# A change to a kernel

A Trainium2 kernel in Tile. Each change is traced through the code before it is run; then its result is given, and at the end why.

## The inputs

From the reference program:

~~~python
D_MODEL = 1024
BATCH = 1
SEQ = 512
DEPTH = 1
EPS = 1e-6
POOL_WINDOWS = (2, 4, 8, 16)
POOL_GROUPS = 4
POOL_WIDTH = D_MODEL // 2
POOL_GROUP_DIM = POOL_WIDTH // POOL_GROUPS
DN_HEADS = 8
DN_HEAD_DIM = 128
DN_WIDTH = DN_HEADS * DN_HEAD_DIM
CONV_WIDTH = 4
CHUNK = 64
PEER_HEADS = 8
N_KEYS = 128
N_EXPERTS = N_KEYS * N_KEYS
PEER_TOPK = 16
PEER_HALF = 128
PEER_QUERY_DIM = 2 * PEER_HALF
PEER_BLOCK = 64
SPLIT_POINTS = (
    POOL_WIDTH,
    POOL_WIDTH + 3 * DN_WIDTH,
    POOL_WIDTH + 4 * DN_WIDTH,
    POOL_WIDTH + 4 * DN_WIDTH + DN_HEADS,
    POOL_WIDTH + 4 * DN_WIDTH + 2 * DN_HEADS,
    POOL_WIDTH + 4 * DN_WIDTH + 2 * DN_HEADS + D_MODEL,
)
IN_COLS = POOL_WIDTH + 4 * DN_WIDTH + 2 * DN_HEADS + 2 * D_MODEL
HEAD_DIM = 64
NSA_HEADS = 8
NSA_KV_HEADS = 2
SWA_HEADS = 8
SWA_KV_HEADS = 2
CMP_BLOCK = 32
CMP_STRIDE = 16
CMP_HIDDEN = 256
SLC_BLOCK = 64
N_SELECT = 16
NSA_WINDOW = 512
SWA_WINDOW = 128
Q_BLOCK = 128
RMS_EPS = 1e-6
NEG = -1e30
def setup_inputs(seed=0):
    out = dict(first_inputs(seed))
    for name, value in second_inputs(seed + 1).items():
        if name != "x":
            out[name + "_2"] = value
    return out
def setup_inputs(seed=0):
    import zlib
    import numpy as np
    out = dict(_drawn_inputs(seed))
    spreads = {}
    factors = {'b_ada_2': 4.03, 'g_post_2': 2.67, 'pe_cmp_k_2': 64.0, 'pe_cmp_v_2': 8.0}
    for name, (base, spread) in spreads.items():
        noise = np.random.default_rng([zlib.crc32(name.encode()), seed]).standard_normal(out[name].shape)
        drawn = base * np.exp(spread * noise) if base else spread * noise
        out[name] = __import__('jax').numpy.asarray(drawn.astype(out[name].dtype))
    for name, factor in factors.items():
        out[name] = (out[name] * factor).astype(out[name].dtype)
    return out
~~~

## The kernel

This version passes the check below. Parts that the changes do not touch are left out, as marked.

~~~python
from contextlib import ExitStack
import numpy as np
import concourse.bass as bass
import concourse.tile as tile
from concourse import mybir
from concourse._compat import with_exitstack
F32 = mybir.dt.float32
F16 = mybir.dt.float16
BF16 = mybir.dt.bfloat16
I32 = mybir.dt.int32
U32 = mybir.dt.uint32
AF = mybir.ActivationFunctionType
ALU = mybir.AluOpType
AX = mybir.AxisListType
PSUM = bass.MemoryType.PSUM
DRAM = bass.MemoryType.DRAM
P = 128
S = 512
D = 1024
KD = 8
NH = 8
# ... lines 22 to 24 left out
PAIRS = [(a, b) for a in range(16) for b in range(16) if (a + 1) * (b + 1) <= 16]
GSC = 16384.0
NPAIR = len(PAIRS)
FIRST = [16, 24, 29, 33, 36, 38, 40, 42, 43, 44, 45, 46, 47, 48, 49, 1000]
PAIR_ROWS = [(0, 1, 16), (1, 1, 8), (2, 1, 5), (3, 1, 4), (4, 1, 3), (5, 3, 2), (8, 8, 1)]
PC = {}
# ... lines 31 to 51 left out
def shape_constants():
    p = np.arange(P)
    c1 = np.zeros((P, NC1), np.float32)
    def put(c, t, name, v):
        o, w = t[name]
        v = np.asarray(v, np.float32)
        c[: v.shape[0], o:o + w] = v.reshape(v.shape[0], w)
# ... lines 59 to 63 left out
    for l in range(7):
        b = 1 << l
        i, j = p[:, None] // b, p[None, :] // b
        lv.append((i % 2 == 1) & (j == i - 1))
# ... lines 68 to 83 left out
    put(c2, C2, "cmp_valid", (np.arange(4)[None] * 128 + p[:, None] >= 31))
    for name, v in (("slope", slopes), ("nslope", -slopes), ("islope", 1 / slopes)):
        put(c2, C2, name, np.broadcast_to(v[None], (P, 8)))
    put(c2, C2, "qs", 0.125 / slopes[np.arange(4)[None] + 4 * (p[:, None] // 64)])
    step = np.append(np.diff([0] + FIRST)[:15], 0)
    c3 = np.concatenate([np.repeat(v, 8) for v in (np.array(FIRST), step, np.arange(16))] + [np.repeat(np.arange(P), 2)])
# ... lines 90 to 98 stand in the diff
GS, GJ, GT = (0,) * 8 + (1, 1, 1, 1), 200, (0, 0)
K0 = 6.0
URGENT = {"d1": (0, 0), "d": (50, 50), "u": (50, 50)}
TK = (1.5, 1.1, 1.0, 0.8)
@with_exitstack
def tile_model(ctx: ExitStack, tc: tile.TileContext, A, out, dbg=None, stop=None):
# ... lines 105 to 109 left out
    V, G, T = nc.vector, nc.gpsimd, nc.tensor
    side = [V]
    act = nc.scalar.activation
    cp = ctx.enter_context(tc.tile_pool(name="consts", bufs=1))
    res = ctx.enter_context(tc.tile_pool(name="resid", bufs=1))
    xp = ctx.enter_context(tc.tile_pool(name="xparts", bufs=1))
    smp = ctx.enter_context(tc.tile_pool(name="small", bufs=2))
    wp = ctx.enter_context(tc.tile_pool(name="wstream", bufs=1))
    banks = {}
    def psum_pools(stack, **sizes):
        banks.clear()
        for name, bufs in sizes.items():
            banks[name] = stack.enter_context(tc.tile_pool(name="ps" + name, bufs=bufs, space=PSUM))
    ps1 = ExitStack()
    psum_pools(ps1, pm=3, pa=4, pt=1)
    drp = ctx.enter_context(tc.tile_pool(name="dram", bufs=1, space=DRAM))
    phase = ExitStack()
    pools = {}
    def slab(name, shape=(P, 512), dt=F32):
        if pools["s"] is None:
            return pools["x"].tile([P, D], F32, tag="ring", name=name, bufs=RING)[:, :512]
        return pools["s"].tile(list(shape), dt, tag="slab", name=name)
    def ptile(name, shape, dt=F32):
        return pools["p"].tile(list(shape), dt, tag="p", name=name)
    def pm(name="pm", shape=(P, 512)):
        return banks["pm"].tile(list(shape), F32, tag="pm", name=name)
    def pa(name="pa", shape=(P, 512)):
        return banks["pa"].tile(list(shape), F32, tag="pa", name=name)
    hT = res.tile([P, KD, S], F32, name="hT")
    for i in range(4):
        nc.sync.dma_start(hT[:, 2 * i:2 * i + 2, :], A["xT"][:, 2 * i:2 * i + 2, :])
    pc = cp.tile([P, NPC], F32, name="pc")
    nc.scalar.dma_start(pc, A["pc"])
    c1 = cp.tile([P, NC1], F32, name="c1")
    nc.sync.dma_start(c1, A["c1"])
    c3 = cp.tile([P, 5 * P], F16, name="c3")
# ... lines 146 to 165 left out
    def pow2(ss, n, nm):
        sb = ss.bitcast(BF16)
        q = "pt" if "pt" in banks else "pm"
        ps = banks[q].tile([P, 1], F32, tag=q, name="ps_ss")
        for u in range(n):
            T.matmul(ps, ones_b, sb[:, 2 * u + 1:2 * u + 2], start=(u == 0), stop=(u == n - 1))
        mi = smp.tile([P, 1], I32, tag="mi", name="mi", bufs=4)
        V.tensor_scalar(mi, ps.bitcast(I32), 1, 0x7F800000, op0=ALU.logical_shift_right, op1=ALU.bitwise_and)
        sc = smp.tile([P, 2], I32, tag="sc" + nm, name="sc" + nm, bufs=(6 if nm == "w" else 1))
        V.tensor_scalar(sc[:, 0:1], mi, -1.0, float(204 << 23), op0=ALU.mult, op1=ALU.add)
        side[0].tensor_scalar(sc[:, 1:2], mi, 1.0, float(50 << 23), op0=ALU.mult, op1=ALU.add)
        f = sc.bitcast(F32)
        return f[:, 0:1], f[:, 1:2]
    seq, place = [], {}
    def plan(key, src, n, kind, group=None, usplit=False):
        place[key] = len(seq)
        seq.append(dict(key=key, src=src, n=n, kind=kind, group=group or key, usplit=usplit))
    plan("ab", A["w_ab"], 320, "split")
    for u in range(26):
        plan(("in", u), A["w_in"][u], 2048, "split")
        if u >= 14:
            plan(("ada", u - 14), A["w_ada"][u - 14], 2048, "raw")
    for u in range(2):
        plan(("pool_up", u), A["w_pool_up"][u], 2048, "split", group="pool_up")
    for u in range(4):
        plan(("dn_up", u), A["w_dn_up"][u], 2048, "split")
# ... lines 192 to 231 stand in the diff
        plan(("in2", u), A["w_in2"][u], 2048, "split")
    for src in range(2):
        plan(("in2", 2 + src), A["w_in2"][2 + src], 2048, "split")
    for u in range(4, 15):
        plan(("in2", u), A["w_in2"][u], 2048, "split")
    for u in range(2):
        plan(("nsa", u), A["w_o_nsa"][u], 2048, "split")
    for u in range(15, 19):
        plan(("in2", u), A["w_in2"][u], 2048, "split")
    for u in range(2):
        plan(("swa", u), A["w_o_swa"][u], 2048, "split")
    for u in range(4):
        plan(("out", u), A["w_out"][u], 2048, "split")
    members = {}
    for e in seq:
# ... lines 247 to 253 stand in the diff
            e = seq[at["load"]]
            e["raw"] = wp.tile([P, 2048], F32, tag="raw", name="raw", bufs=4)
            nc.sync.dma_start(e["raw"][:, :e["n"]], e["src"])
            at["load"] += 1
        if loads:
            return
        def stat():
            e = seq[at["stat"]]
            at["stat"] += 1
            if e["kind"] == "raw":
                return
            m = members[e["group"]]
            j = m.index(e)
            if j == 0:
                gstat[e["group"]] = smp.tile([P, 4], F32, tag="ss", name="ss", bufs=4)
            junk = wp.tile([P, 2048], BF16, tag="junk", name="junk", bufs=1)
            ss = gstat[e["group"]]
            act(junk[:, :e["n"]], e["raw"][:, :e["n"]], AF.Square, accum_out=ss[:, j:j + 1])
            if j == len(m) - 1:
                s, inv = pow2(ss, len(m), "w")
                for x in m:
                    x["s"], x["inv"] = s, inv
        def split_unit():
            e = seq[at["split"]]
            if e["kind"] != "raw":
                n = e["n"]
# ... lines 280 to 286 stand in the diff
                e["sp"] = sp
            at["split"] += 1
        def ahead(k):
            key = seq[at[k]]["key"]
            name = "d1" if key[0] == "d" and (key[1] < R1 or key[1] // 2 in order[1:2]) else key[0]
            p = URGENT.get(name, (0, 0))[k == "split"]
            return tc.high_priority(p) if p else ExitStack()
        while at["stat"] <= min(i + STAT, len(seq) - 1):
# ... lines 295 to 301 stand in the diff
    def need(key):
        i = place[key]
        advance(i)
        e = seq[i]
        assert e["kind"] == "raw" or "sp" in e, key
        return e
    def raw(key):
        e = need(key)
        return e["raw"][:, :e["n"]]
    def descale(e, isx, k=1.0):
        d = smp.tile([P, 1], F32, tag="dsc", name="dsc", bufs=6)
        side[0].tensor_scalar(d, e["inv"], isx, k, op0=ALU.mult, op1=ALU.mult)
        return d
    def mm3(ps, wh, wl, xh, xl, start, stop):
        T.matmul(ps, wh, xh, start=start, stop=False)
        T.matmul(ps, wh, xl, start=False, stop=False)
        T.matmul(ps, wl, xh, start=False, stop=stop)
    def proj3(ps, e, o, x):
        w = e["sp"].rearrange("p a (c k m) -> p a c k m", c=2, k=KD)
        for k in range(KD):
            mm3(ps, w[:, 0, o, k], w[:, 1, o, k], x[k][0], x[k][1], k == 0, k == KD - 1)
    def norm_add(nm, x, w=None, eng=V):
        n = x.shape[-1]
        sq = slab("sq")[:, :n]
        act(sq, x, AF.Square, scale=1.0 if w is None else w)
        if "acc" in nm:
            eng.tensor_tensor(nm["acc"], nm["acc"], sq, op=ALU.add)
        else:
            nm["acc"] = sq
    def norm_cols(nm):
        nt = nm["acc"].shape[-1] // P
        ps = pa("ps_n", (P, 4))
# ... lines 334 to 336 left out
    def rstd_cols(v):
        r = smp.tile([P, 4], F32, tag="rstd", name="rstd", bufs=6)[:, 0:v.shape[-1]]
        act(r, v, AF.Sqrt, bias=epsc, scale=1.0 / D)
        V.reciprocal(r, r)
        return r
    def cols_bcast(r):
        nt = r.shape[-1]
        ps = pa("ps_nb")
        for i in range(nt):
            T.matmul(ps[:, i * P:i * P + P], r[:, i:i + 1].to_broadcast([P, P]), ident, start=True, stop=True)
        return ps[:, 0:nt * P]
    def weight_bound(wcol, n, nm):
        jk = smp.tile([P, 16], F32, tag="wbj", name="wbj", bufs=1)
        ss = smp.tile([P, 4], F32, tag="wbs", name="wbs", bufs=1)
        V.scalar_tensor_tensor(jk[:, :n], wcol, 1.0, wcol, op0=ALU.mult, op1=ALU.mult, accum_out=ss[:, 0:1])
        return pow2(ss, 1, nm)
    def norm3_scale(wname, nm):
        w = pcol(wname)
        s, inv = weight_bound(w, 8, nm)
        sx = cp.tile([P, 3], F32, name="sx" + nm)
        V.tensor_scalar(sx[:, 0:1], s, 1.0 / 32.0, None, op0=ALU.mult)
        V.tensor_scalar(sx[:, 1:2], inv, 32.0, None, op0=ALU.mult)
        ws = cp.tile([P, 8], F32, name="ws" + nm)
        V.tensor_scalar(ws, w, sx[:, 0:1], None, op0=ALU.mult)
        return ws, sx[:, 1:2], (s, inv)
    def norm3(nm, sl, ws, each=None, pool=False):
# ... lines 363 to 384 left out
    pools["s"] = phase.enter_context(tc.tile_pool(name="slab1", bufs=22))
    pools["q"] = phase.enter_context(tc.tile_pool(name="q8", bufs=6))
# ... lines 387 to 391 left out
    ws, isx, _ = norm3_scale("mix_norm_w", "m")
    norm3(nrm, slice(0, S), ws, pool=True)
# ... lines 394 to 396 left out
        ps = pm("ps_in")
# ... lines 398 to 405 left out
    ps = pm("ps_ab")
# ... lines 407 to 420 left out
    def delta_gen(half, q4, k4, v4_):
        h0 = half * 4
        st = None
        yield
        for n in range(NCH):
# ... lines 426 to 429 left out
            cb = lambda t: t[:, n, h0:h0 + 4, None].to_broadcast([P, 4, P])
# ... lines 431 to 435 left out
            for r in range(4):
                g1 = gcol[:, n, h0 + r:h0 + r + 1]
# ... lines 438 to 451 left out
            L = d2
# ... lines 453 to 477 left out
            for l in range(1, 7):
                lm = slab("lm")
                G.tensor_tensor(v4(lm), v4(L), lb(l), op=ALU.mult)
                px = pa("ps_x")
# ... lines 482 to 520 left out
            if n < NCH - 1:
# ... lines 522 to 524 left out
                s2 = slab("st")
# ... lines 526 to 531 left out
                st = s2
# ... lines 533 to 544 left out
        V.scalar_tensor_tensor(ab_[r8], xa_[r8], 0.0, ab_[r8], op0=ALU.max, op1=ALU.add)
# ... lines 546 to 564 left out
        V.tensor_tensor(becol, ecol_g, bcol, op=ALU.mult)
# ... lines 566 to 606 left out
    for _ in range(GJ):
# ... lines 608 to 611 left out
    nc.scalar.dma_start(crow, bass.AP(tensor=A["c"].tensor, offset=A["c"].offset, ap=[[0, P], [1, D]]))
# ... lines 613 to 621 left out
        ps, dsc = in_tile(24 + g)
        steps(1, GT[0])
        t = slab("xa")
        act(t, ps, AF.Copy, scale=dsc)
# ... lines 626 to 631 left out
    def pool_sum(g):
# ... lines 633 to 635 left out
        while sh < win_:
            s2 = slab("psum")
# ... lines 638 to 648 left out
        ps = pa("ps_pool")
        T.matmul(ps, pwt[:, g, :], pds[g], start=True, stop=True)
        o = pds[g]
        act(o, ps, AF.Copy, scale=pcol("pool_scale")[:, g:g + 1])
# ... lines 653 to 656 left out
        act(hi, v, AF.Copy, scale=s)
        V.scalar_tensor_tensor(lo, v, s, hi, op0=ALU.mult, op1=ALU.subtract)
    for h in range(NH):
        ps, dsc = in_tile(28 + h)
# ... lines 661 to 683 left out
        ps = pa("ps_rb")
# ... lines 685 to 689 left out
        G.tensor_tensor(z, z, o, op=ALU.mult)
# ... lines 691 to 694 left out
        ps, dsc = in_tile(36 + j)
# ... lines 696 to 701 left out
        act(t, ps, AF.Sigmoid, scale=dsc)
# ... lines 703 to 747 left out
        V.tensor_scalar(c[:, 1:2], e["inv"], inv, 2.0 ** 16, op0=ALU.mult, op1=ALU.mult)
# ... lines 749 to 751 left out
    for u in range(2):
# ... lines 753 to 756 left out
        for c in range(4):
# ... lines 758 to 760 left out
            dt_ = u * 4 + c
            V.scalar_tensor_tensor(gates[dt_], ps, dsc, gates[dt_], op0=ALU.mult, op1=ALU.mult)
    merged = []
    for u in range(4):
# ... lines 765 to 769 left out
        for c in range(2):
            dt_ = u * 2 + c
# ... lines 772 to 780 left out
    ws2, isx2, (s_w, inv_w) = norm3_scale("ffn_norm_w", "f")
    nrm = [{}, {}]
    dscs = {}
    def mix(u, c, sl):
        e = need(("mix", u))
        if u not in dscs:
            dscs[u] = descale(e, rg[:, 1:2])
        o = xs[u * 2 + c][:, sl]
        ps = pm("ps_mo")[:, :sl.stop - sl.start]
        proj3(ps, e, c, [(a[:, sl], b[:, sl]) for a, b in merged])
        V.scalar_tensor_tensor(o, ps, dscs[u], o, op0=ALU.mult, op1=ALU.add)
        for i, h in enumerate((HA, HB)):
# ... lines 793 to 797 left out
    for u in range(2):
        for c in range(2):
            mix(u, c, slice(0, S))
# ... lines 801 to 812 left out
    px = phase.enter_context(tc.tile_pool(name="px", bufs=1))
    pools["x"] = px
    side[0] = G
    stage1 = ExitStack()
    s1 = stage1.enter_context(tc.tile_pool(name="stage1", bufs=1))
    pools["s"] = stage1.enter_context(tc.tile_pool(name="slab2", bufs=14))
    keys = raw("keys").rearrange("p (j m) -> p j m", j=16)
    xrow = px.tile([P, D], F32, tag="row", name="xrow")
    for i in range(2):
        act(xrow[:, i * 512:i * 512 + 512], xps[i], AF.Copy, scale=isx2)
    xnd = [(a[:, P:], b[:, P:]) for a, b in xn]
    vi = s1.tile([P, 2048], F32, name="vi")
    val = vi[:, 0:1024].rearrange("p (t f h k) -> p t f h k", t=4, f=2, h=NH)
    idx = vi.bitcast(U32)[:, 1024:2048].rearrange("p (t f h k) -> p t f h k", t=4, f=2, h=NH)
    def top16(items):
        for v, w, bv, bi in items:
            V.max(bv[:, 0:8], v)
        for v, w, bv, bi in items:
            V.max_index(bi[:, 0:8], bv[:, 0:8], v)
        for v, w, bv, bi in items:
            V.match_replace(w, bv[:, 0:8], v, -3.0e38)
        for v, w, bv, bi in items:
            V.max(bv[:, 8:16], w)
        for v, w, bv, bi in items:
            V.max_index(bi[:, 8:16], bv[:, 8:16], w)
    wk = cp.tile([P, 2], F32, name="wk")
    V.tensor_scalar(wk[:, 0:1], s_w, 2.0 ** -37, None, op0=ALU.mult)
    V.tensor_scalar(wk[:, 1:2], inv_w, 2.0 ** 23, None, op0=ALU.mult)
# ... lines 841 to 886 stand in the diff
        if s < P:
            V.scalar_tensor_tensor(r, r, 1.0, xrow, op0=ALU.mult, op1=ALU.mult, accum_out=rowu[:, s:s + 1])
            if s == P - 1:
                act(rowu, rowu, AF.Gelu)
                V.tensor_tensor(rowg, rowg, rowu, op=ALU.mult)
            return
        s -= P
        g = rowg[:, s:s + 1]
        if not ysum:
            y = pools["2"].tile([P, D], F32, tag="ysum", name="ysum", bufs=1)
            V.tensor_scalar(y, r, g, None, op0=ALU.mult)
# ... lines 898 to 912 stand in the diff
    def rows_done():
        tick(1000)
        y = ysum[0]
        for i in range(2):
            ps = pa("ps_yt")
            for j in range(4):
# ... lines 919 to 988 stand in the diff
        nc.scalar.copy(i2T[:, sl], ps[:, 2 * P:3 * P])
        act(ghT[:, sl], ps[:, 0:P], AF.Copy, scale=GSC)
        V.scalar_tensor_tensor(glT[:, sl], ps[:, 0:P], GSC, ghT[:, sl], op0=ALU.mult, op1=ALU.subtract)
    def gate_chunk(ch):
        stg = [s1.tile([P, 64, 32], F32, tag="stg", name="stg", bufs=3) for _ in range(2)]
        for o8 in range(4):
            t0 = ch * 32 + o8 * 8
            B, Ah, Al = (slab(n_, (P, 4, P, 2), F16) for n_ in ("ohB", "ohA", "ohL"))
            im = iota_m[:, None].to_broadcast([P, 4, P, 2])
            col = lambda t: t[:, t0:t0 + 8].rearrange("p (q e) -> p q e", e=2)[:, :, None, :].to_broadcast([P, 4, P, 2])
            V.tensor_tensor(Ah, im, col(i1T), op=ALU.is_equal)
            V.tensor_tensor(B, im, col(i2T), op=ALU.is_equal)
            V.tensor_tensor(Al, Ah, col(glT), op=ALU.mult)
            A2 = slab("ohH", (P, 4, P, 2), F16)
# ... lines 1003 to 1016 left out
    for j in range(16):
        if j % 2 == 0:
            early(QD[j // 2])
        h, f = divmod(j, 2)
        e = need(("q", j // 2))
        if j < 2:
            if j == 0:
                qps = [pm("ps_q"), pm("ps_q")]
                for sl in (HA, HB):
                    for c in range(2):
                        proj3(qps[c][:, sl], e, c, [(a[:, sl], b[:, sl]) for a, b in xn])
            ps = qps[j]
        else:
            ps = pm("ps_q")
            proj3(ps, e, j % 2, xn)
        if "dsc" not in e:
            e["dsc"] = descale(e, isx2)
        qT = slab("pq")
        act(qT, ps, AF.Copy, scale=e["dsc"])
        ps = pa("ps_sc")
        for tt in range(4):
            T.matmul(ps[:, tt * P:(tt + 1) * P], qT[:, tt * P:(tt + 1) * P], keys[:, j, :], start=True, stop=True)
        sc, sc2 = slab("sc"), slab("sc2")
# ... lines 1040 to 1045 stand in the diff
        gelu[g] = t
    def load_gates(g, q=nc.sync):
        gt = pools["2"].tile([P, TD // 32, 4, 32], F32, tag="gt", name="gt", bufs=2)
        hf, o = divmod(g * 4, 64)
# ... lines 1050 to 1058 stand in the diff
            hi, lo = (v.rearrange("p i (c t) -> p c i t", t=32) for v in (ct[:, 0], ct[:, 1].bitcast(BF16)))
            V.scalar_tensor_tensor(t, gt, ca[:, 0:1], t, op0=ALU.mult, op1=ALU.mult)
# ... lines 1061 to 1083 stand in the diff
                norm_add(nm[2], x, pcol("final_norm_w")[:, dt_:dt_ + 1], eng=G)
            elif piece is None:
                tick(TK[1] if 2 * q >= R1 else TK[2])
    for op in PLAN.split():
        if op == "D":
# ... lines 1089 to 1124 stand in the diff
        t = smp.tile([P, 4], F32, tag="r1b", name="r1b", bufs=2)[:, :n // P]
        V.tensor_tensor(t, r1, r1, op=ALU.mult)
        V.tensor_tensor(t, t, pB, op=ALU.mult)
        r2 = rstd_cols(t)
        V.tensor_tensor(r2, r2, r1, op=ALU.mult)
        t = cols_bcast(r2)
        for k in range(KD):
            v = slab("nv")[:, :n]
            V.scalar_tensor_tensor(v, xs[k][:, sl], gss[:, k:k + 1], t, op0=ALU.mult, op1=ALU.mult)
            act(xn[k][0][:, sl], v, AF.Identity, bias=gss[:, 8 + k:9 + k])
            V.scalar_tensor_tensor(xn[k][1][:, sl], v, gss[:, 8 + k:9 + k], xn[k][0][:, sl],
# ... lines 1136 to 1142 stand in the diff
    lp = phase.enter_context(tc.tile_pool(name="late", bufs=1))
    c2 = lp.tile([P, NC2], F32, name="c2")
    nc.scalar.dma_start(c2, A["c2"])
    def k2(name):
        o, w = C2[name]
        return c2[:, o:o + w]
    def p2(ct):
        e = need(("in2", ct // 2))
        if ct < 2:
            ps = p01[ct]
        else:
            ps = pm("ps_in2")
            proj3(ps, e, ct % 2, xn)
        if "dsc" not in e:
            e["dsc"] = descale(e, ish2)
        return ps, e["dsc"]
    def tproj(ct, nm, f=AF.Copy, k=None):
        ps, dsc = p2(ct)
        if k is not None:
            d = smp.tile([P, 1], F32, tag="dq", name="dq", bufs=2)
# ... lines 1163 to 1165 left out
        act(t, ps, f, scale=dsc)
        return t
    wn = [need(("nat", u)) for u in range(2)]
    ndsc = descale(wn[0], ish2)
    vnat, gnsa = [], []
    def first(sl):
        e = need(("in2", 0))
        for c in range(2):
            proj3(p01[c][:, sl], e, c, [(a[:, sl], b[:, sl]) for a, b in xn])
    for tt in range(4):
        ps = pm("ps_nat")
        for k in range(KD):
            w = wn[k // 4]["sp"][:, :, :4 * 408].rearrange("p a (k m) -> p a k m", k=4)[:, :, k % 4, :]
            sl = slice(tt * P, (tt + 1) * P)
# ... lines 1180 to 1182 left out
            T.matmul(ps[:, 0:408], xl, w[:, 0], start=False, stop=(k == KD - 1))
        t = slab("vnat")
        act(t[:, 0:384], ps[:, 0:384], AF.Copy, scale=ndsc)
        act(t[:, 384:408], ps[:, 384:408], AF.Sigmoid, scale=ndsc)
        vnat.append(t)
        if tt == 2:
            p01 = [pa("ps_in2") for _ in range(2)]
            first(slice(0, 384))
    first(slice(384, 512))
    w1s = {}
    for src in range(2):
        for u in range(2):
            for i in range(4):
                t = slab("cmpw")
                nc.sync.dma_start(t, A["w_cmp1"][src, u][:, i * 512:i * 512 + 512])
# ... lines 1198 to 1200 left out
    nc.scalar.dma_start(wc2, A["w_cmp2"])
# ... lines 1202 to 1204 left out
    for src in range(2):
        ps, dsc = p2(src)
        pk = lp.tile([P, 2, S], F32, tag="pack", name="pack", bufs=2)
        for g in range(2):
            gs = slice(g * 64, g * 64 + 64)
# ... lines 1210 to 1218 left out
    psum_pools(ps2, pm=2, pa=3, pp=2, po=1)
# ... lines 1220 to 1252 left out
    def cmp_probs(qt):
        qsl = slice(qt * P, qt * P + P)
        pg = [pa("ps_c"), pa("ps_c")]
        for r in range(4):
            for g in range(2):
                gs = slice(g * 64, g * 64 + 64)
# ... lines 1259 to 1261 left out
        for g in range(2):
            g4 = lambda t: t.rearrange("p (r c) -> p r c", r=4)
            V.tensor_tensor(g4(s_[:, g * 124:g * 124 + 124]), g4(pg[g][:, 0:124]),
                            cmp_dist[:, qt, None, :].to_broadcast([P, 4, 31]), op=ALU.add)
        s3 = s_[:, 0:248].rearrange("p (h c) -> p h c", h=NH)
# ... lines 1267 to 1269 left out
        V.tensor_tensor(s3, s3, bc(mx), op=ALU.subtract)
# ... lines 1271 to 1277 left out
        V.tensor_tensor(s3, s3, bc(l_), op=ALU.mult)
# ... lines 1279 to 1294 left out
    def scores_a(j, qt):
        nk = (qt + 1) * P
# ... lines 1297 to 1320 left out
    def values_a(j, qt, po):
        nk = (qt + 1) * P
        mx, ss = state.pop((j, qt))
        nm = smp.tile([P, 2, 2], F32, tag="nma", name="nma", bufs=2)
        l_ = smp.tile([P, 2, 2], F32, tag="la", name="la", bufs=2)
        V.tensor_tensor(nm, mx, nsl[:, None, HP(j)].to_broadcast([P, 2, 2]), op=ALU.mult)
        for br in range(2):
            for e in range(2):
                act(ss[br, e][:, :nk], ss[br, e][:, :nk], AF.Exp, bias=nm[:, br, e:e + 1],
                    scale=2.0 ** -(j + 4 * e + 1), accum_out=l_[:, br, e:e + 1])
        V.reciprocal(l_, l_)
        gates_ = vnat[qt][:, 392:408].rearrange("p (b h) -> p b h", b=2)[:, :, HP(j)]
        V.tensor_tensor(l_, l_, gates_, op=ALU.mult)
# ... lines 1334 to 1355 left out
    def scores_b(j):
        mx = smp.tile([P, 4, 2], F32, tag="mxb", name="mxb", bufs=2)
        ss = {}
        for q2 in range(2):
            pss = [pa("ps_s"), pa("ps_s")]
            for qt in (q2 * 2, q2 * 2 + 1):
                kt0 = max(qt - 1, 0)
                nk = (qt + 1 - kt0) * P
# ... lines 1364 to 1367 left out
            for e in range(2):
                ss[q2, e] = s_ = slab("s")
                for qt in (q2 * 2, q2 * 2 + 1):
                    nk = P if qt == 0 else 256
                    c = qt % 2 * 256
                    V.tensor_tensor_reduce(out=s_[:, c:c + nk], in0=pss[e][:, c:c + nk], in1=k2("dist_swa")[:, -nk:],
                                           scale=1.0, scalar=-3.0e38, op0=ALU.add, op1=ALU.max,
                                           accum_out=mx[:, qt, e:e + 1])
        state[j, "b"] = (mx, ss)
    def values_b(j, po):
        mx, ss = state.pop((j, "b"))
        b4 = lambda t: t[:, None, HP(j)].to_broadcast([P, 4, 2])
        nm = smp.tile([P, 4, 2], F32, tag="nmb", name="nmb", bufs=2)
        l_ = smp.tile([P, 4, 2], F32, tag="lb", name="lb", bufs=2)
        es = smp.tile([P, 4, 2], F32, tag="esb", name="esb", bufs=2)
        V.tensor_tensor(mx, mx, b4(sinks), op=ALU.max)
        V.tensor_tensor(nm, mx, b4(nsl), op=ALU.mult)
        for qt in range(4):
            for e in range(2):
                nk = P if qt == 0 else 256
# ... lines 1388 to 1392 left out
        V.tensor_tensor(l_, l_, es, op=ALU.add)
        V.reciprocal(l_, l_)
        for q2 in range(2):
# ... lines 1396 to 1398 left out
            for e in range(2):
                for qt in (q2 * 2, q2 * 2 + 1):
                    nk = P if qt == 0 else 256
# ... lines 1402 to 1414 left out
        V.tensor_scalar(d, dsc, 0.5, None, op0=ALU.mult)
# ... lines 1416 to 1418 left out
        ps, dsc = p2(zc + 2 * j + ab)
        d = half(dsc)
        t = slab("zt")
        act(t, ps, AF.Tanh, scale=d)
        V.scalar_tensor_tensor(t, t, 1.0, ps, op0=ALU.add, op1=ALU.mult)
# ... lines 1424 to 1427 left out
        V.scalar_tensor_tensor(t, t, d, po, op0=ALU.mult, op1=ALU.mult)
# ... lines 1429 to 1432 left out
        ps, dsc = p2(21 + i)
        t = slab("mgate")
        act(t, ps, AF.Tanh, scale=half(dsc))
# ... lines 1436 to 1442 left out
    pos = {}
    for i, (j, x) in enumerate(units):
        if i + 1 < len(units):
            scores(units[i + 1])
        if x in (0, "b"):
            pos[j] = po = banks["po"].tile([P, 512], F32, tag="po", name="ps_o")
# ... lines 1449 to 1465 left out
    for i in range(2):
        s_, inv = pow2(o_ss[i], 4, f"o{i}")
# ... lines 1468 to 1479 left out
    for ab, nm in enumerate(("nsa", "swa")):
        for u in range(2):
# ... lines 1482 to 1492 left out
            for c in range(4):
# ... lines 1494 to 1496 left out
                dt_ = u * 4 + c
# ... lines 1498 to 1515 left out
        ps = pm("ps_out")[:, :sl.stop - sl.start]
# ... lines 1517 to 1543 left out
def layout(i):
    f = lambda a: np.asarray(a)
    L = {}
# ... lines 1547 to 1562 left out
    for nm in ("a_log", "dt_bias"):
        o, _ = PC[nm]
# ... lines 1565 to 1573 left out
    order = [part * 8 + half * 4 + r for half in range(2) for part in range(3) for r in range(4)]
# ... lines 1575 to 1582 left out
    L["w_query"] = _units(_tiles(f(i["peer_w_query"])[0]), 2)
# ... lines 1584 to 1588 left out
    up = f(i["peer_up"])[0].reshape(64, 2, P, D)
# ... lines 1590 to 1602 left out
    nat = np.concatenate([kvs[:, 128:], kvw[:, 128:], kvb[:, 128:], gn], 1)
# ... lines 1604 to 1626 left out
~~~

## The check

Each version is built for the chip and then run in the instruction-level simulator with its race detector on. The run must end, and the outputs must be finite and agree with the reference within bounds. A version can fail by a data race, a semaphore race, a deadlock, NaN or inf, wrong values, a read of memory that it has not written, or a refusal by the build. The simulator fills memory that was never written with NaN and refuses most reads of bytes that still belong to an earlier tile. Tile gives a tile its slot at its first write; tiles of one tag take their slots in the order in which the code first writes them, while other ready work may be reordered; a deadlock over slots is found when the kernel is built. The race detector takes semaphore waits and drains, with what follows from them, as order. Queue order serves between TensorE's matmuls and transposes, except in the row-tile case below; on another engine it does not order a compute instruction's write after an earlier compute instruction's read, whatever the distance. It also counts as data races, when nothing orders them, two engines on one PSUM bank and 32-partition quadrant, reads included; two matmuls from different row tiles of one tiling mode into one bank and quadrant; and two Pool instructions in which different Q7 cores both read or both write the same 16 partitions, the cores being counted from each operand's start partition. A wait on an engine's compute instruction covers its earlier compute instructions. Most reads of SBUF or PSUM bytes last written under another tensor's name are refused, padding included.

## Change 1, to the kernel above

~~~diff
--- before.py
+++ after.py
@@ -90,9 +90,10 @@
     return c1, c2, np.broadcast_to(c3[None], (P, c3.size)).astype(np.float16)
 R1 = 20
 TD = 384
-RING = 4
-GB = 3
-PLAN = "s0 D s1 D g0 D g1 D g2 D g3 D s2 D g4 D g5 D g6 D g7 D s3 g8 D g9 g10 D g11"
+RING = 5
+SPB = 2
+GB = 4
+PLAN = "D s1 D g0 D g1 D g2 D g3 D s2 D g4 D g5 D g6 D g7 D s3 g8 D g9 g10 D g11"
 QD = (0, 1, 1, 1, 1, 1, 1, 1)
 SL3 = 40
 DEC = 17
@@ -192,40 +193,47 @@
     for u in range(4):
         plan(("mix", u), A["w_mix_out"][u], 2048, "split")
     plan("keys", A["keys"], 2048, "raw")
-    nd = 0
-    for u in range(8):
-        for g in range(nd, nd + QD[u]):
-            for v in range(2):
-                plan(("d", g, v), A["down"][g * 2 + v], 2048, "split", group=("d", g))
-        nd += QD[u]
-        plan(("q", u), A["w_query"][u], 2048, "split")
     order, fresh = [], list(range(R1 // 2, 16))
     for i in range(R1 // 2):
         order.append(i)
         while fresh and len(order) * R1 < (i + 1) * 32:
             order.append(fresh.pop(0))
-    events = [("D", g) for g in range(R1)]
-    prep = lambda q: [("D" if g >= R1 else "L", g) for g in (2 * q, 2 * q + 1)]
-    pre = {i: prep(q) for i, q in enumerate(order)}
-    for i in range(16):
-        if i == 0:
-            events += pre[0] + [("C", order[0])] + [e for e in pre[1] if e[0] == "D"]
-            if pre[1][0][0] == "L":
-                events += pre[1]
+    early_ = lambda q: 2 * q < R1
+    halves_ = lambda q: [("D", g, u) for g in (2 * q, 2 * q + 1) for u in range(2)]
+    slots = [[[] for _ in range(4)] for _ in order]
+    last_ = 1
+    for i, q in enumerate(order):
+        if i > 1 and not early_(q):
+            free = [s for w in slots[max(last_ - 1, 0):i - 1] for s in w]
+            for j, x in enumerate(halves_(q)):
+                free[j * len(free) // 4].append(x)
+            last_ = i
+    stage2 = [("L", order[0])] + ([("L", order[1])] if early_(order[1]) else halves_(order[1])) + [("C", order[0])]
+    for i, q in enumerate(order):
         if i + 1 < 16:
-            events.append(("C", order[i + 1]))
-        if i + 2 < 16 and pre[i + 2][0][0] == "L":
-            events += pre[i + 2]
-        events.append(("U", order[i]))
-        if i + 2 < 16 and pre[i + 2][0][0] == "D":
-            events += pre[i + 2]
-    for e, g in events[nd:]:
-        if e == "D":
-            for u in range(2):
-                plan(("d", g, u), A["down"][g * 2 + u], 2048, "split", group=("d", g))
-        elif e == "U":
-            for u in range(4):
-                plan(("u", g, u), A["up"][g * 4 + u], 2048, "split", usplit=g != order[15] or u < 2)
+            stage2.append(("C", order[i + 1]))
+        if i + 2 < 16 and early_(order[i + 2]):
+            stage2.append(("L", order[i + 2]))
+        for u in range(4):
+            stage2 += [("U", q, u)] + slots[i][u]
+    def plan_down(g, u):
+        plan(("d", g, u), A["down"][g * 2 + u], 2048, "split")
+    nd = 0
+    for u in range(8):
+        for g in range(nd, nd + QD[u]):
+            plan_down(g, 0)
+            plan_down(g, 1)
+        nd += QD[u]
+        plan(("q", u), A["w_query"][u], 2048, "split")
+    for g in range(nd, R1):
+        plan_down(g, 0)
+        plan_down(g, 1)
+    for x in stage2:
+        if x[0] == "D":
+            plan_down(*x[1:])
+        elif x[0] == "U":
+            q, u = x[1:]
+            plan(("u", q, u), A["up"][q * 4 + u], 2048, "split", usplit=q != order[15] or u < 2)
     for u in range(2):
         plan(("nat", u), A["w_nat"][u], 4 * 408, "split", group="nat")
     for u in range(2):
@@ -247,7 +255,7 @@
         members.setdefault(e["group"], []).append(e)
     at = {"load": 0, "stat": 0, "split": 0}
     LOAD, STAT, SPLIT = 3, 3, 1
-    gstat = {}
+    gstat, hold = {}, [place["nat", 0]]
     rq = {"t": -K0, "in": 0, "out": 0}
     def advance(i, loads=False, split=0):
         while at["load"] <= min(i + LOAD, len(seq) - 1):
@@ -280,7 +288,7 @@
                 if e["usplit"]:
                     sp = pools["2"].tile([P, 2, 2048], F16, tag="usp", name="usp", bufs=2)
                 else:
-                    sp = wp.tile([P, 2, 2048], F16, tag="sp", name="sp", bufs=3)
+                    sp = wp.tile([P, 2, 2048], F16, tag="sp", name="sp", bufs=SPB)
                 act(sp[:, 0, :n], e["raw"][:, :n], AF.Copy, scale=e["s"])
                 rq["lo"] = V.scalar_tensor_tensor(sp[:, 1, :n], e["raw"][:, :n], e["s"], sp[:, 0, :n],
                                                   op0=ALU.mult, op1=ALU.subtract)
@@ -295,7 +303,7 @@
             with ahead("stat"):
                 stat()
         while at["split"] <= min(i + (split or SPLIT), len(seq) - 1):
-            if seq[at["split"]]["kind"] != "raw" and "s" not in seq[at["split"]]:
+            if seq[at["split"]]["kind"] != "raw" and "s" not in seq[at["split"]] or at["split"] == hold[0]:
                 break
             with ahead("split"):
                 split_unit()
@@ -841,46 +849,39 @@
     first_, step_, iota_ = (c3[:, i * P:(i + 1) * P].rearrange("p (a h) -> p a h", h=NH) for i in range(3))
     ged = drp.tile([R1, P, 4 * TD], F32, name="gedram")
     rowg = px.tile([P, P], F32, name="rowg")
-    rowi = px.tile([P, P], I32, name="rowi")
+    rowi = [px.tile([P, 64], I32, name="rowi") for _ in range(2)]
     rowu = px.tile([P, P], F32, name="rowu")
     iota_m = c3[:, 3 * P:].rearrange("p (m e) -> p m e", e=2)
     selT = s1.tile([P, 4, TD], F16, name="selT")
     i1T, i2T, ghT, glT = (selT[:, i] for i in range(4))
     gd = drp.tile([TD // 32, 2, P, 64, 32], F32, name="gdram")
-    rows_on = []
+    lim = [0]
     gelu, gts, cexp, csg, yds = {}, {}, {}, {}, {}
-    last = [0]
-    def expert_down(g):
-        if g < R1:
-            t = s1.tile([P, TD // 32, 4, 32], F32, tag="gelu", name="gelu", bufs=2)
-        else:
-            t = pools["2"].tile([P, TD // 32, 4, 32], F32, tag="gelu", name="gelu", bufs=GB)
-        gs = None
-        for i in range(4):
-            e = need(("d", g, i // 2))
-            last[0] = place["d", g, i // 2]
-            if gs is None:
-                gs = descale(e, isx2)
-                cs = smp.tile([P, 2], F32, tag="cs", name="cs", bufs=R1 + 4)
-                G.tensor_scalar(cs[:, 0:1], e["s"], wk[:, 0:1], None, op0=ALU.mult)
-                G.tensor_scalar(cs[:, 1:2], e["inv"], wk[:, 1:2], None, op0=ALU.mult)
-                csg[g] = cs
+    def expert_down(g, u):
+        if u == 0:
+            pool, n = (s1, 2) if g < R1 else (pools["2"], GB)
+            gelu[g] = pool.tile([P, TD // 32, 4, 32], F32, tag="gelu", name="gelu", bufs=n)
+        t, e = gelu[g], need(("d", g, u))
+        gs = descale(e, isx2)
+        if g // 2 not in csg:
+            csg[g // 2] = smp.tile([P, 2, 4], F32, tag="cs", name="cs", bufs=R1 // 2 + 3)
+        cs, j = csg[g // 2], g % 2 * 2 + u
+        G.tensor_scalar(cs[:, 0, j:j + 1], e["s"], wk[:, 0:1], None, op0=ALU.mult)
+        G.tensor_scalar(cs[:, 1, j:j + 1], e["inv"], wk[:, 1:2], None, op0=ALU.mult)
+        for c in range(2):
             ps = pm("ps_d")
-            proj3(ps[:, :TD], e, i % 2, xnd)
-            act(t[:, :, i], ps[:, :TD].rearrange("p (c t) -> p c t", t=32), AF.Gelu, scale=gs)
-            if rows_on:
-                tick(TK[0] if g >= R1 else TK[3], 2 * P if g >= R1 else P - 1)
-        if g < R1:
-            nc.scalar.dma_start(ged[g], t.rearrange("p c i t -> p (c i t)"))
-        else:
-            gelu[g] = t
-    LAG = 3
+            proj3(ps[:, :TD], e, c, xnd)
+            act(t[:, :, 2 * u + c], ps[:, :TD].rearrange("p (c t) -> p c t", t=32), AF.Gelu, scale=gs)
+            tick(TK[0] if g >= R1 else TK[3])
+        if g < R1 and u:
+            nc.scalar.dma_start(ged[g], gelu.pop(g).rearrange("p c i t -> p (c i t)"))
+    LAG = RING - 1
     rows_, ysum = {}, []
     def fetch(s):
         r = px.tile([P, D], F32, tag="ring", name="ring", bufs=RING)
         src = A["down_rows"] if s < P else A["up_rows"]
         G.indirect_dma_start(out=r, out_offset=None, in_=src,
-                             in_offset=bass.IndirectOffsetOnAxis(ap=rowi[:, s % P:s % P + 1], axis=0))
+                             in_offset=bass.IndirectOffsetOnAxis(ap=rowi[s % P // 64][:, s % 64:s % 64 + 1], axis=0))
         rows_[s] = r
     def row_step(s):
         r = rows_.pop(s)
@@ -898,15 +899,16 @@
             ysum.append(y)
         else:
             V.scalar_tensor_tensor(ysum[0], r, g, ysum[0], op0=ALU.mult, op1=ALU.add)
-    def tick(n, most=2 * P):
-        rq["t"] = min(rq["t"] + n, most)
-        while rq["in"] < LAG:
-            fetch(rq["in"])
-            rq["in"] += 1
-        while rq["out"] < min(int(rq["t"]), 2 * P):
-            while rq["in"] <= min(rq["out"] + LAG, 2 * P - 1):
+    def tick(n):
+        if not lim[0]:
+            return
+        rq["t"] = min(rq["t"] + n, lim[0])
+        while rq["out"] < int(rq["t"]) or rq["in"] < LAG:
+            while rq["in"] <= min(rq["out"] + LAG, lim[0] - 1):
                 fetch(rq["in"])
                 rq["in"] += 1
+            if rq["out"] >= int(rq["t"]):
+                break
             with tc.issue_after(rq["ins" if "ins" in rq else "lo"].ins):
                 row_step(rq["out"])
             rq["out"] += 1
@@ -919,70 +921,73 @@
                 T.transpose(ps[:, j * P:(j + 1) * P], y[:, (i * 4 + j) * P:(i * 4 + j + 1) * P], ident)
             o = hT[:, i * 4:i * 4 + 4, 0:P]
             V.tensor_tensor(o, o, ps.rearrange("p (j m) -> p j m", j=4), op=ALU.add)
-    ev = list(events)
+    done = [0]
     def early(n=1):
         for _ in range(n):
-            if ev[0] == ("D", R1 - 1) or ev[0][1] < R1 and ev[0][0] == "D":
-                expert_down(ev.pop(0)[1])
+            expert_down(done[0], 0)
+            expert_down(done[0], 1)
+            done[0] += 1
     def over_a(o, a, b, op):
-        V.tensor_tensor(o, a, b[:, :, None, :].to_broadcast([P, 16, 16, NH]), op=op)
+        V.tensor_tensor(o, a, b[:, :, None, :].to_broadcast([P, 16, 16, b.shape[-1]]), op=op)
     def sum_a(o, t):
         n = 8
         while n:
             d = t[:, 0:n] if n > 1 else o
             V.tensor_tensor(d if n > 1 else o[:, None], t[:, 0:n], t[:, n:2 * n], op=ALU.add)
             n //= 2
-    def select(tt):
-        ih = smp.tile([P, 2, 16, NH], F16, tag="ih", name="ih", bufs=1)
-        V.tensor_copy(ih, idx[:, tt].rearrange("p f h k -> p f k h"))
-        di = smp.tile([P, 16, NH], F16, tag="di", name="di", bufs=1)
+    def select(tt, h0=0, h1=NH):
+        nh, hs = h1 - h0, slice(h0, h1)
+        nk = nh * 16
+        ih = smp.tile([P, 2, 16, nh], F16, tag="ih", name="ih", bufs=1)
+        V.tensor_copy(ih, idx[:, tt, :, hs].rearrange("p f h k -> p f k h"))
+        di = smp.tile([P, 16, nh], F16, tag="di", name="di", bufs=1)
         V.memset(di[:, 15], 0.0)
         V.tensor_tensor(di[:, 0:15], ih[:, 0, 1:16], ih[:, 0, 0:15], op=ALU.subtract)
-        cand = slab("cand")[:, :NH * NPAIR].rearrange("p (h c) -> p h c", h=NH)
+        cand = slab("cand")[:, :nh * NPAIR].rearrange("p (h c) -> p h c", h=nh)
         o = 0
         for a0, na, nb in PAIR_ROWS:
             n = na * nb
-            shp = [P, NH, na, nb]
+            shp = [P, nh, na, nb]
             V.tensor_tensor(cand[:, :, o:o + n].rearrange("p h (a b) -> p h a b", a=na),
-                            val[:, tt, 0, :, a0:a0 + na, None].to_broadcast(shp),
-                            val[:, tt, 1, :, None, 0:nb].to_broadcast(shp), op=ALU.add)
+                            val[:, tt, 0, hs, a0:a0 + na, None].to_broadcast(shp),
+                            val[:, tt, 1, hs, None, 0:nb].to_broadcast(shp), op=ALU.add)
             o += n
         tp = slab("tp")
-        top = tp[:, 0:P].rearrange("p (h k) -> p h k", h=NH)
-        ex = tp[:, P:2 * P].rearrange("p (h k) -> p h k", h=NH)
-        pos = tp.bitcast(U32)[:, 3 * P:4 * P].rearrange("p (h k) -> p h k", h=NH)
-        c2_ = slab("cand2").rearrange("p (h c) -> p h c", h=NH)
-        top16([(cand[:, h, :], c2_[:, h, :NPAIR], top[:, h], pos[:, h]) for h in range(NH)])
-        p16, st, i1, i2 = (smp.tile([P, 16, NH], F16, tag=t, name=t, bufs=1) for t in ("p16", "st", "i1", "i2"))
+        top = tp[:, 0:nk].rearrange("p (h k) -> p h k", h=nh)
+        ex = tp[:, P:P + nk].rearrange("p (h k) -> p h k", h=nh)
+        pos = tp.bitcast(U32)[:, 3 * P:3 * P + nk].rearrange("p (h k) -> p h k", h=nh)
+        c2_ = slab("cand2")[:, :nh * 64].rearrange("p (h c) -> p h c", h=nh)
+        top16([(cand[:, h, :], c2_[:, h, :NPAIR], top[:, h], pos[:, h]) for h in range(nh)])
+        p16, st, i1, i2 = (smp.tile([P, 16, nh], F16, tag=t, name=t, bufs=1) for t in ("p16", "st", "i1", "i2"))
         ge, t1, t2 = (s1.tile([P, 64, 32], F32, tag="stg", name="stg", bufs=3).rearrange("p i t -> p (i t)")
-                      .bitcast(F16)[:, 0:2048].rearrange("p (a k h) -> p a k h", a=16, k=16) for _ in range(3))
-        each = lambda t: t[:, None].to_broadcast([P, 16, 16, NH])
+                      .bitcast(F16)[:, 0:256 * nh].rearrange("p (a k h) -> p a k h", a=16, k=16) for _ in range(3))
+        each = lambda t: t[:, None].to_broadcast([P, 16, 16, nh])
         V.tensor_copy(p16, pos.rearrange("p h k -> p k h"))
-        over_a(ge, each(p16), first_, ALU.is_ge)
-        over_a(t2, ge, step_, ALU.mult)
+        over_a(ge, each(p16), first_[:, :, 0:nh], ALU.is_ge)
+        over_a(t2, ge, step_[:, :, 0:nh], ALU.mult)
         over_a(t1, ge, di, ALU.mult)
         sum_a(st, t2)
         sum_a(i1, t1)
         V.tensor_tensor(st, p16, st, op=ALU.subtract)
-        V.tensor_tensor(i1, i1, ih[:, 0, 0:1].to_broadcast([P, 16, NH]), op=ALU.add)
-        over_a(ge, each(st), iota_, ALU.is_equal)
+        V.tensor_tensor(i1, i1, ih[:, 0, 0:1].to_broadcast([P, 16, nh]), op=ALU.add)
+        over_a(ge, each(st), iota_[:, :, 0:nh], ALU.is_equal)
         over_a(t2, ge, ih[:, 1], ALU.mult)
         sum_a(i2, t2)
-        V.tensor_tensor(ex, top, top[:, :, 0:1].to_broadcast([P, NH, 16]), op=ALU.subtract)
+        V.tensor_tensor(ex, top, top[:, :, 0:1].to_broadcast([P, nh, 16]), op=ALU.subtract)
         act(ex, ex, AF.Exp)
-        sm = smp.tile([P, NH, 1], F32, tag="sm", name="sm", bufs=1)
+        sm = smp.tile([P, nh, 1], F32, tag="sm", name="sm", bufs=1)
         V.tensor_reduce(sm, ex, AX.X, ALU.add)
         V.reciprocal(sm, sm)
-        w = rowg if tt == 0 else tp[:, P:2 * P]
-        V.tensor_tensor(w.rearrange("p (h k) -> p h k", h=NH), ex, sm.to_broadcast([P, NH, 16]), op=ALU.mult)
+        w = rowg[:, h0 * 16:h1 * 16] if tt == 0 else tp[:, P:2 * P]
+        V.tensor_tensor(w.rearrange("p (h k) -> p h k", h=nh), ex, sm.to_broadcast([P, nh, 16]), op=ALU.mult)
         if tt == 0:
             V.tensor_scalar(i1, i1, float(P), None, op0=ALU.mult)
-            V.tensor_tensor(rowi.rearrange("p (h k) -> p k h", h=NH), i1, i2, op=ALU.add)
+            V.tensor_tensor(rowi[h0 // 4].rearrange("p (h k) -> p k h", h=nh), i1, i2, op=ALU.add)
             return
         sl = slice((tt - 1) * P, tt * P)
         ps = pa("ps_tr")
         for i, v in enumerate((i1, i2)):
-            V.tensor_copy(tp[:, (2 + i) * P:(3 + i) * P].rearrange("p (h k) -> p k h", h=NH), v)
+            V.tensor_copy(tp[:, (2 + i) * P:(3 + i) * P].rearrange("p (h k) -> p k h", h=nh), v)
         for i in range(3):
             T.transpose(ps[:, i * P:(i + 1) * P], tp[:, (1 + i) * P:(2 + i) * P], ident)
         nc.scalar.copy(i1T[:, sl], ps[:, P:2 * P])
@@ -1040,6 +1045,9 @@
         nc.scalar.copy(sc, ps)
         top16([(sc[:, tt * P:(tt + 1) * P], sc2[:, tt * P:(tt + 1) * P], val[:, tt, f, h], idx[:, tt, f, h])
                for tt in range(4)])
+        if j % 8 == 7:
+            select(0, j // 8 * 4, j // 8 * 4 + 4)
+            lim[0] = 64 + j // 8 * 64
     def load_gelu(g):
         t = pools["2"].tile([P, TD // 32, 4, 32], F32, tag="gelu", name="gelu", bufs=GB)
         nc.sync.dma_start(t.rearrange("p c i t -> p (c i t)"), ged[g])
@@ -1050,9 +1058,11 @@
         q.dma_start(gt.rearrange("p c i t -> p c (i t)"), gd[:, hf, :, o:o + 4, :].rearrange("c p i t -> p c (i t)"))
         gts[g] = gt
     def combine(*gs):
-        ca, cb = (csg[g] for g in gs)
-        V.tensor_tensor(ca[:, 0:1], ca[:, 0:1], cb[:, 0:1], op=ALU.min)
-        V.tensor_tensor(ca[:, 1:2], ca[:, 1:2], cb[:, 1:2], op=ALU.max)
+        cs = csg[gs[0] // 2]
+        ca = smp.tile([P, 2], F32, tag="ca", name="ca", bufs=3)
+        V.tensor_reduce(ca[:, 0:1], cs[:, 0], AX.X, ALU.min)
+        V.tensor_reduce(ca[:, 1:2], cs[:, 1], AX.X, ALU.max)
+        csg[gs[0] // 2] = ca
         for g in gs:
             t, gt = gelu.pop(g), gts.pop(g)
             ct = pools["2"].tile([P, 2, 4, TD], F16, tag="cexp", name="cexp", bufs=4)
@@ -1061,23 +1071,23 @@
             nc.scalar.copy(hi, t)
             V.tensor_tensor(lo, t, hi, op=ALU.subtract)
             cexp[g] = ct
-    def expert_up(q, piece=None, nm=None):
+    def expert_up(q, u, piece=None, nm=None):
         sl = piece or slice(0, TD)
         n = sl.stop - sl.start
-        for dt_ in range(KD):
-            e = need(("u", q, dt_ // 2))
-            if (q, dt_ // 2) not in yds:
-                yds[q, dt_ // 2] = smp.tile([P, 1], F32, tag="yd", name="yd", bufs=5)
-                G.tensor_tensor(yds[q, dt_ // 2], e["inv"], csg[2 * q][:, 1:2], op=ALU.mult)
+        e = need(("u", q, u))
+        if (q, u) not in yds:
+            yds[q, u] = smp.tile([P, 1], F32, tag="yd", name="yd", bufs=5)
+            G.tensor_tensor(yds[q, u], e["inv"], csg[q][:, 1:2], op=ALU.mult)
+        w8 = e["sp"].rearrange("p a (i m) -> p a i m", i=8)
+        for dt_ in (2 * u, 2 * u + 1):
             ps = pm("ps_u") if piece and dt_ % 2 else pa("ps_u")
-            w8 = e["sp"].rearrange("p a (i m) -> p a i m", i=8)
             for i in range(8):
                 ct = cexp[2 * q + i // 4]
                 w = w8[:, :, i, dt_ % 2 * P:(dt_ % 2 + 1) * P]
                 ch, cl = ct[:, 0, i % 4, sl], ct[:, 1, i % 4, sl].bitcast(BF16)
                 mm3(ps[:, :n], w[:, 0], w[:, 1], ch, cl, i == 0, i == 7)
             o = xs[dt_][:, P + sl.start:P + sl.stop]
-            rq["ins"] = V.scalar_tensor_tensor(o, ps[:, :n], yds[q, dt_ // 2], o, op0=ALU.mult, op1=ALU.add)
+            rq["ins"] = V.scalar_tensor_tensor(o, ps[:, :n], yds[q, u], o, op0=ALU.mult, op1=ALU.add)
             if nm is not None:
                 x = xs[dt_][:, nm[0]]
                 norm_add(nm[1], x)
@@ -1089,36 +1099,35 @@
             early()
         elif op[0] == "s":
             select(int(op[1:]))
-            if op == "s0":
-                rows_on.append(1)
         else:
             gate_chunk(int(op[1:]))
-    while ev[0][0] == "D" and ev[0][1] < R1:
-        early()
+    early(R1 - done[0])
     stage1.close()
     pools["2"] = phase.enter_context(tc.tile_pool(name="stage2", bufs=1))
     pools["s"] = None
     nU, lg = 0, [g for q in order for g in (2 * q, 2 * q + 1)]
     for g in lg[:2]:
         load_gates(g, nc.scalar)
-    for e_, g in ev:
-        if e_ == "D":
-            expert_down(g)
-        elif e_ == "L":
-            load_gelu(g)
-        elif e_ == "C":
-            combine(2 * g, 2 * g + 1)
+    lim[0] = 2 * P
+    for x in stage2:
+        if x[0] == "D":
+            expert_down(*x[1:])
+        elif x[0] == "L":
+            load_gelu(2 * x[1])
+            load_gelu(2 * x[1] + 1)
+        elif x[0] == "C":
+            combine(2 * x[1], 2 * x[1] + 1)
             nU += 2
-            for x in lg[nU:nU + 2]:
-                load_gates(x)
-        elif e_ == "U":
-            if g != order[15]:
-                expert_up(g)
+            for g in lg[nU:nU + 2]:
+                load_gates(g)
+        elif x[1] != order[15]:
+            expert_up(*x[1:])
     rows_done()
     x2s = []
     for sl, pc_ in ((slice(0, 384), slice(0, 256)), (slice(384, 512), slice(256, 384))):
         nm = (sl, {}, {})
-        expert_up(order[15], pc_, nm)
+        for u in range(4):
+            expert_up(order[15], u, pc_, nm)
         n = sl.stop - sl.start
         pA, pB = norm_cols(nm[1]), norm_cols(nm[2])
         r1 = rstd_cols(pA)
@@ -1136,7 +1145,7 @@
                                    op0=ALU.add, op1=ALU.subtract)
         x2s.append((sl, r1))
     phase.close()
-    side[0] = V
+    side[0], hold[0] = V, None
     if stop == "peer":
         return
     pools["s"] = phase.enter_context(tc.tile_pool(name="slab3", bufs=SL3))
~~~

### Trace

1. Hunks in order.
 - Constants: RING 4→5 ([P,1024] F32, 4 KiB a slot), SPB=2 for tag "sp" (was 3, 8 KiB a slot), GB 3→4 (6 KiB a slot), PLAN without `s0`.
 - Weight plan: `stage2` list, half units `("d",g,u)`, each its own group.
 - `hold` stops the split at `place["nat",0]`; the "sp" pool takes SPB.
 - `rowi` becomes a list of two [P,64] I32 tiles in pool `px`.
 - `expert_down(g,u)`, `cs` [P,2,4], `fetch` index, `LAG = RING - 1`.
 - `tick` limited by `lim[0]`.
 - `select(tt,h0,h1)`, called for token tile 0 at j=7 and j=15.
 - `combine` reduces `cs` into `ca`; `expert_up(q,u)`; stage-2 driver; `hold[0]` cleared after the phase.

2. Space. `wp` loses 8 KiB; ring gains 4 KiB; stage 2 gains 6 KiB of gelu. Stage 1 shrinks by about 4 KiB and stage 2 grows by about 2 KiB. The total depends on lines left out, so it cannot be formed.

3. Does the new plan agree with the order of use? With R1=20, `order` comes to 0,10,1,11,2,3,12,4,5,13,6,14,7,8,15,9. `order[1]`=10 is not early, so stage2 starts L0, D20 halves, D21 halves, C0, then C10, L1, U0. For i=3 (q=11), `slots[0:2]` has 8 places and the four halves go to 0,2,4,6. For i=6, `slots[2:5]`; for i=14, `slots[10:13]`. The halves of order[i] all lie before iteration i-1, where its C stands. The plan and the driver walk the same list, so `need` advances monotonically up to the units of `order[15]`, which `expert_up` asks for twice, once per piece.

4. Gelu slots with GB=4. At start L0 writes two (g=0,1) and D20, D21 two more: four live. C0 pops two before L1 writes g=2,3. D22 follows after C10 has popped 20 and 21. No tile needs a fifth live slot. The count closes on `t, gt = gelu.pop(g), gts.pop(g)`.

5. `cs` tiles: bufs 13, ten early pairs plus pairs in flight. Each is read in `combine` and then replaced by `ca`. With `order[1]` and later fresh pairs, at most ten early and one or two fresh are live. `ca` has 3 slots; it is read by `yds` of its own q, and C runs one pair ahead, so two are live.

6. SPB=2 against `wn = [need(("nat", u)) for u in range(2)]`. Both nat units stay live to tt=3, yet `first(slice(0, 384))` at tt=2 reads the sp of ("in2",0), a third tile. Its first write waits on the release of nat 0, whose last reader is tt=2 or tt=3's matmul (k<4). Does tt=3 wait for `first`? The tt=3 matmuls write a "pm" tile, `first` writes "pa" tiles; no data edge leads from `first` to tt=3. Other ready work may be reordered ahead, so the matmuls of tt=3 can go first. It is a tight place, but no cycle shows in the printed lines.

7. Half selection at j=7: `h, f = divmod(j, 2)` has written val and idx for heads 0 to 3, both f, which is what `hs` reads. At j=15 heads 4 to 7. `first_[:, :, 0:nh]` is a constant repeated over heads, so slicing is right. `cand` holds 4·50 columns, `tp` slices of 64 columns; `ge` has 256·4=1024 F16. rowg gets columns 0:64 then 64:128. These shapes match.

8. `tick`: before j=7 `lim[0]`=0 returns at once. Afterwards t ≤ 64, fetches run up to s=min(out+4,63). At lim=128, s up to 127; at lim=256 the up rows, s=128..255. The first fetch happens after select, so the bytes of `rowi[0]` are written. `rq["lo"]` exists from earlier splits.

9. Now the index tiles: `rowi = [px.tile([P, 64], I32, name="rowi") for _ in range(2)]`, in `px` with `bufs=1`, with no `tag` and no `bufs`. Do the two tiles own separate slots? Where neither a tag nor an offset is given the name serves as the tag, and tiles of one tag share that tag's slots, as many as the pool's `bufs` where the call gives none, here one. All other printed sets of simultaneously live tiles either carry differing names (`"sx" + nm`, `"ws" + nm`) or an explicit bufs. So both `rowi` tiles compete for one slot.

10. Following that through. `rowi[0]` is first written in `select(0,0,4)` at j=7 and takes the slot. `rowi[1]` is first written in `select(0,4,8)` at j=15 by `V.tensor_tensor(rowi[h0 // 4]...)`, and must wait until every accessor of `rowi[0]` is done. Those accessors come from `ap=rowi[s % P // 64][:, s % 64:s % 64 + 1]`: s=0..63 and also s=128..191, the up rows.

11. Can the gathers for s=128..191 run before `rowi[1]` is written? They write "ring" tiles, whose slots come in code order: the gather of s=128 comes after those of s=64..127, which read `rowi[1]`. Their five ring slots cannot be passed over. Besides, row 128's use reads rowg after the product with rowu, which needs s=64..127. So `rowi[1]` waits on the release of `rowi[0]`, that on gather 128, and that on gather 64, which reads `rowi[1]`. The cycle holds in every order of scheduling.

12. Remaining: `hold[0]` equals `place["nat",0]` until the phase closes, then None, which no index equals; nothing before needs nat. In `combine`, `V.tensor_reduce` of [P,4] F32 slices with min and max is an ordinary VectorE operation; the `cs` slots j=0..3 are all written by then, two g times two u. These close on `G.tensor_scalar(cs[:, 0, j:j + 1], ...)` running once per half.

13. Weighing. The certain fault is the shared single slot of the two `rowi` tiles: the second's first write waits on readers of the first that themselves come after the second's readers. It would be met when the build allocates slots, before any simulation. The nat/in2 sharing of two sp slots is a lesser risk of the same kind. The forecast is a deadlock over slots; the remaining doubt is whether untagged tiles of one name really share.

Verdict before the run: it deadlocks (chance of passing: 13 in 100).

### Result

The version deadlocked.

~~~text
DeadlockException: Deadlock detected!
Tile rowi_5483 (needed by I-7748, InstTensorTensor from kernel.py::985) is waiting for a slot of tag 'rowi' (without tag= or offset=, a tile's tag is its name) of pool 'px' (bufs=1); all of that tag's slots are held by rowi_5482.
Tile i1_7970 (needed by I-7986, InstTensorTensor from kernel.py::936) is waiting for a slot of tag 'i1' (without tag= or offset=, a tile's tag is its name) of pool 'small' (bufs=1); all of that tag's slots are held by i1_7716.
Tile i2_7971 (needed by I-7994, InstTensorTensor from kernel.py::936) is waiting for a slot of tag 'i2' (without tag= or offset=, a tile's tag is its name) of pool 'small' (bufs=1); all of that tag's slots are held by i2_7717.
Tile ih_9310 (needed by I-9311, InstTensorCopy from kernel.py::942) is waiting for a slot of tag 'ih' (without tag= or offset=, a tile's tag is its name) of pool 'small' (bufs=1); all of that tag's slots are held by ih_7913.
Tile di_10703 (needed by I-10704, InstMemset from kernel.py::944) is waiting for a slot of tag 'di' (without tag= or offset=, a tile's tag is its name) of pool 'small' (bufs=1); all of that tag's slots are held by di_9312.
Tile sp_11819 (needed by I-11820, InstActivation from kernel.py::292) is waiting for a slot of tag 'sp' (without tag= or offset=, a tile's tag is its name) of pool 'wstream' (bufs=2); all of that tag's slots are held by sp_11645, sp_11732.
Tile ps_d_11770 (needed by I-11771, InstMatmult from kernel.py::324) is waiting for a slot of tag 'pm' of pool 'pspm' (bufs=3); all of that tag's slots are held by ps_d_11653, ps_d_11684, ps_d_11739.
Tile raw_12013 (needed by I-12014, InstDMACopy from kernel.py::264) is waiting for a slot of tag 'raw' (without tag= or offset=, a tile's tag is its name) of pool 'wstream' (bufs=4); all of that tag's slots are held by raw_11633, raw_11720, raw_11807, raw_11893.
[cut]
~~~

## Trying a fix

Steps 9 to 11 found it: rowi_5483, needed by I-7748, waits on the one slot of tag 'rowi' (pool 'px', bufs=1) that rowi_5482 holds. The later lines likely follow; the list is cut. Each half needs its own tag, which distinct names supply.

~~~diff
--- before.py
+++ after.py
@@ -850,5 +850,5 @@
     ged = drp.tile([R1, P, 4 * TD], F32, name="gedram")
     rowg = px.tile([P, P], F32, name="rowg")
-    rowi = [px.tile([P, 64], I32, name="rowi") for _ in range(2)]
+    rowi = [px.tile([P, 64], I32, name=f"rowi{i}") for i in range(2)]
     rowu = px.tile([P, P], F32, name="rowu")
     iota_m = c3[:, 3 * P:].rearrange("p (m e) -> p m e", e=2)
~~~

With tags rowi0 and rowi1, the second selection writes without waiting for gathers 128 to 191, so the cycle is gone. The cost is one more 256-byte slot per partition, and the space total rests on left-out lines. The two sp slots shared by the nat units and in2 stay tight, but the matmuls of tt=3 need nothing from first. A pass is likely, with space and a hidden second deadlock as the doubts. Chance of passing: 72 in 100.

The patched version passed the check.

The run bears out the cause, and the patch cures the fault: each half of the row indices owns a slot, and no order is added. A tag for each half was not the only way: `bufs=2` under the one name would also have given each a slot. Nothing of the change is given up; the price is one more 256-byte slot per partition. The forecast's two doubts, space and a second deadlock, did not come true in this build. The patched version was not run on a chip.

## Why change 1 failed

The rule that decides the case is printed in the message: without `tag=` or `offset=` a tile's tag is its name, so two untagged tiles made under one name share the slots of that tag, here the one that the pool gives. Before change 1 a single `rowi` tile of [P, P] held all the indices, so nothing competed for the slot.

On a chip. The build stops while the instructions are being ordered, so no program exists and nothing reaches a chip.

The trace in hindsight. Steps 9 to 11 decided it. The message confirms the tag rule that step 13 still doubted.

Step 9 goes too far with "All other printed sets": `pg = [pa("ps_c"), pa("ps_c")]` makes two tiles of one name with no count in the call; there the pool's own `bufs` serves.

Step 6's doubt is settled for this build: the patched version keeps two "sp" slots and passes, so the wait on sp_11819 was no separate fault. Step 2's total still cannot be formed from the printed lines, but the space sufficed.

To carry over. When one tile becomes several, check whether they share a tag, given by `tag=` or by the name, and whether its `bufs` covers all that are live together; if not, see whether any use of an earlier tile must wait for a later one.
